# A change to a kernel

A Trainium2 kernel in Tile. Each change is traced through the code before it is run; then its result is given, and at the end why.

## The inputs

From the reference program:

~~~python
D_MODEL = 1024
BATCH = 1
SEQ = 1024
DEPTH = 1
RET_HEADS = 4
RET_DK = 256
RET_DV = 512
RET_CHUNK = 128
RET_QK_W = RET_HEADS * RET_DK
RET_V_W = RET_HEADS * RET_DV
ATT_GROUPS = ((128, 1), (512, 4), (2048, 16))
N_ATT_GROUPS = len(ATT_GROUPS)
ATT_HEADS_PER_GROUP = 4
ATT_HEAD_DIM = 128
ATT_GROUP_W = ATT_HEADS_PER_GROUP * ATT_HEAD_DIM
N_ATT_HEADS = N_ATT_GROUPS * ATT_HEADS_PER_GROUP
REL_BUCKETS = 32
REL_MAX_DIST = 2048
D_FF = 4 * D_MODEL
N_BRANCHES = 2
RMS_EPS = 1e-6
GN_EPS = 1e-5
ROPE_BASE = 10000.0
IN_SIZES = ([RET_QK_W, RET_QK_W, RET_V_W, RET_V_W]
            + [ATT_GROUP_W] * (3 * N_ATT_GROUPS)
            + [D_MODEL] * N_BRANCHES)
IN_COLS = sum(IN_SIZES)
IN_OFFSETS = [sum(IN_SIZES[:i + 1]) for i in range(len(IN_SIZES) - 1)]
kernel_name = "hybrid_retention_dilated_attn_block"
_drawn_inputs = setup_inputs
def setup_inputs(seed: int = 0) -> dict:
    key = jax.random.key(seed)
    ks = jax.random.split(key, 18)
    nrm = jax.random.normal
    f32 = jnp.float32
    return {
        "x": nrm(ks[0], (BATCH, SEQ, D_MODEL), f32),
        "c": nrm(ks[1], (BATCH, D_MODEL), f32),
        "w_ada": nrm(ks[2], (DEPTH, D_MODEL, 6 * D_MODEL), f32) * D_MODEL ** -0.5,
        "b_ada": nrm(ks[3], (DEPTH, 6 * D_MODEL), f32) * 0.02,
        "norm1_g": 1.0 + 0.02 * nrm(ks[4], (DEPTH, D_MODEL), f32),
        "w_in": nrm(ks[5], (DEPTH, D_MODEL, IN_COLS), f32) * D_MODEL ** -0.5,
        "rel_bias": nrm(ks[6], (REL_BUCKETS, N_ATT_HEADS), f32) * 0.5,
        "ret_gn_g": 1.0 + 0.02 * nrm(ks[7], (DEPTH, RET_V_W), f32),
        "ret_gn_b": 0.02 * nrm(ks[8], (DEPTH, RET_V_W), f32),
        "w_ret_out": nrm(ks[9], (DEPTH, RET_V_W, D_MODEL), f32) * RET_V_W ** -0.5,
        "w_att_out": nrm(ks[10], (DEPTH, ATT_GROUP_W, D_MODEL), f32) * ATT_GROUP_W ** -0.5,
        "w_o": nrm(ks[11], (DEPTH, D_MODEL, D_MODEL), f32) * D_MODEL ** -0.5,
        "norm2_g": 1.0 + 0.02 * nrm(ks[12], (DEPTH, D_MODEL), f32),
        "w_ff1": nrm(ks[13], (DEPTH, D_MODEL, D_FF), f32) * D_MODEL ** -0.5,
        "w_ff2": nrm(ks[14], (DEPTH, D_FF, D_MODEL), f32) * D_FF ** -0.5,
        "norm_f_g": 1.0 + 0.02 * nrm(ks[15], (D_MODEL,), f32),
    }
def setup_inputs(seed=0):
    import zlib
    import numpy as np
    out = dict(_drawn_inputs(seed))
    spreads = {}
    factors = {'norm1_g': 5.291,
     'ret_gn_g': 21.418,
     'ret_gn_b': 21.525,
     'norm2_g': 13.749,
     'norm_f_g': 21.063,
     'rel_bias': 14.762}
    for name, (base, spread) in spreads.items():
        noise = np.random.default_rng([zlib.crc32(name.encode()), seed]).standard_normal(out[name].shape)
        drawn = base * np.exp(spread * noise) if base else spread * noise
        out[name] = __import__('jax').numpy.asarray(drawn.astype(out[name].dtype))
    for name, factor in factors.items():
        out[name] = (out[name] * factor).astype(out[name].dtype)
    return out
~~~

## The kernel

This version passes the check below. Parts that the changes do not touch are left out, as marked.

~~~python
import itertools
import math
from contextlib import ExitStack
import numpy as np
import concourse.bass as bass
import concourse.tile as tile
from concourse import mybir
from concourse._compat import with_exitstack
F32 = mybir.dt.float32
F32R = mybir.dt.float32r
AF = mybir.ActivationFunctionType
ALU = mybir.AluOpType
AX = mybir.AxisListType
P = 128
D = 1024
S = 1024
NK = D // P
H = 4
C = 128
NC = S // C
# ... lines 21 to 34 left out
CS_ONE = 140
# ... lines 36 to 62 left out
                raw = self.pool.tile([P, 1024], F32, tag="raw", name=f"raw{i}")
# ... lines 64 to 107 left out
def block_kernel(ctx, tc, io, stop=None, dbg=None):
# ... lines 109 to 113 left out
    cst = ctx.enter_context(tc.tile_pool(name="cst", bufs=1))
    wraw = ctx.enter_context(tc.tile_pool(name="wraw", bufs=3))
    whl = ctx.enter_context(tc.tile_pool(name="whl", bufs=3))
# ... lines 117 to 128 left out
    def ps_s(name, shape=(P, 512)):
        return PS["p"].tile(list(shape), F32, tag="s", bufs=PS["n"], name=name)
    vec = cst.tile([P, VC_W], F32, name="vec")
    ct = cst.tile([P, CS_W], F32, name="ct")
    mods = cst.tile([P, 48], F32, name="mods")
# ... lines 134 to 141 left out
    ones = ct[:, CS_ONE:CS_ONE + 1]
    mhalf = ct[:, CS_MH:CS_MH + 8]
    SH1, SC1, G1, SH2, SC2, G2 = (8 * i for i in range(6))
# ... lines 145 to 152 left out
    def mm3(outs, w, xs, first, last, skip=False):
        wh, wl = w
        for o, (xh, xl) in zip(outs, xs):
            nc.tensor.matmul(o, wl, xh, start=first, stop=False, skip_group_check=skip)
        for o, (xh, xl) in zip(outs, xs):
            nc.tensor.matmul(o, wh, xl, start=False, stop=False, skip_group_check=skip)
        for o, (xh, xl) in zip(outs, xs):
            nc.tensor.matmul(o, wh, xh, start=False, stop=last, skip_group_check=skip)
# ... lines 161 to 165 left out
    class Blocks:
# ... lines 167 to 184 left out
                    src = {"11": b11, "12": b12, "22": b22}[n]
                kind = self.slots.pop(0)
                t = self.place(kind, f"{self.name}w{q}{n}")
                nc.scalar.copy(t[:, :512], src)
                self.flush()
                self.low = q, n, t, src
                self.w[q, n] = t, kind
        def flush(self):
            if self.low:
                _, _, t, src = self.low
                self.low = None
                nc.vector.tensor_sub(t[:, 512:], src, fv(t[:, :512]))
        def mm(self, q, n, ms=range(4)):
            if self.low and self.low[:2] == (q, n):
                self.flush()
            bank = BANK[n]
            ps = self.ps.setdefault(q, [None] * 4)
            if ps[bank] is None:
                ps[bank] = ps_s(f"{self.name}p{q}{bank}")
            t, kind = self.w[q, n]
            for m in ms:
                mm3([ps[bank]], (t[:, m * P:m * P + P], t[:, 512 + m * P:512 + m * P + P]), [self.x[OPERAND[n], m]],
                    m == 0 and n not in ("12", "s4", "22"), m == 3, True)
            if ms[-1] == 3 and self.kept(kind):
                self.slots.append(kind)
        def post(self, q, n):
            a, d, b, c = self.ps[q]
            if n == "11":
                self.t[q] = self.temps(f"{self.name}t{q}")
                nc.scalar.copy(self.t[q][0], a)
                return
            u, v = self.t[q]
            if n == "s2":
                nc.vector.tensor_sub(u, u, b)
                nc.vector.tensor_sub(v, c, u)
                self.out(q, "22", v, d)
            elif n == "12":
                self.out(q, "11", a)
            elif n == "22":
                self.out(q, "21", c, u)
            elif n == "s4":
                self.out(q, "12", u, d)
        def run(self, items, sums, before=lambda q, n: None, after=lambda q, n: None, ahead=()):
            items_ahead = lambda i: i + 1 < len(items) and items[i + 1][1] in ahead
            for i, (q, n) in enumerate(items):
                before(q, n)
                self.mm(q, n)
                if n in ahead:
                    self.post(q, n)
                while sums and len(self.slots) > 1:
                    self.prep(sums.pop(0))
                if not items_ahead(i):
                    self.flush()
                if n not in ahead:
                    self.post(q, n)
                after(q, n)
    r0 = ExitStack()
    right0 = r0.enter_context(tc.tile_pool(name="right0", bufs=1, side="right"))
    cb = right0.tile([P, 1024], F32, name="cb")
    hpool_ctx = ExitStack()
    hpool = hpool_ctx.enter_context(tc.tile_pool(name="hpool", bufs=1))
    hh = [hpool.tile([P, S], F32R, name=f"hh{k}") for k in range(NK)]
    hl = [hpool.tile([P, S], F32R, name=f"hl{k}") for k in range(NK)]
    def halves(h, l):
        return [(h[:, :512], l[:, :512]), (h[:, 512:], l[:, 512:])]
    hx = [halves(hh[k], hl[k]) for k in range(NK)]
    decay = right0.tile([P, H * C], F32, name="decay")
    cs = right0.tile([P, 2, S], F32, name="cossin")
    x_ctx = ExitStack()
    xpool = x_ctx.enter_context(tc.tile_pool(name="xpool", bufs=1, reuse_waits="tile"))
    def x4(name, dt=F32):
        return xpool.tile([P, 1024], dt, tag="x", bufs=26, name=name)
    xt = [x4(f"xt{k}") for k in range(NK)]
    rb1 = x4("rb1")
    onehot = [x4("onehot0"), x4("onehot1")]
    rows = [x4("rows"), onehot[1][:, 384:]]
    brow_d = [dram.tile([12, 384], F32, name=f"browd{g}") for g in range(3)]
    bias_d = [[dram.tile([P, 384], F32, name=f"biasd{g}_{a}") for a in range(4)] for g in range(3)]
    early = {}
    def early_load(k):
# ... lines 265 to 271 stand in the diff
        for b in range(nb):
            nc.tensor.matmul(ss[:, b:b + 1], acc[:, b * P:(b + 1) * P], ones, start=True, stop=True)
        if meanwhile:
            meanwhile()
        return rstd_of(ss[:, :nb], name, pool)
    def rstd_of(ss, name, pool):
        nb = ss.shape[1]
        rs = pool.tile([P, 8], F32, tag="rs", bufs=2, name=name + "rs")
        nc.vector.tensor_scalar(rs[:, :nb], ss, 1.0 / D, RMS_EPS, op0=ALU.mult, op1=ALU.add)
        nc.gpsimd.tensor_tensor(rs[:, :nb], rs[:, :nb], mhalf[:, :nb], op=ALU.pow)
        return rs
    def rstd_bcast(rs, b0, nb, name):
        rb = ps_s(name + "rb")
        for b in range(nb):
            nc.tensor.matmul(rb[:, b * P:(b + 1) * P], rs[:, b0 + b:b0 + b + 1].to_broadcast([P, P]),
                             ident, start=True, stop=True)
        return rb[:, :nb * P]
# ... lines 289 to 295 stand in the diff
    def startup(issue, prepare, limits):
        limits = iter(limits)
        first["release"] = lambda: issue(next(limits))
        crow, orow = x4("crow")[:1], x4("orow")[:1, :P]
# ... lines 300 to 328 stand in the diff
        first["rb"] = [rstd_bcast(rs, 4 * j, 4, f"n1{j}") for j in range(2)]
        prepare(1)
# ... lines 331 to 339 stand in the diff
        r = bias_cut(rows, g)[:12]
        nc.scalar.copy(r, ps)
    def bias_out(g):
        nc.sync.dma_start(brow_d[g], bias_cut(rows, g)[:12])
        for a in range(4):
            src = brow_d[g][4 * g + a:4 * g + a + 1]
            nc.sync.dma_start(bias_d[g][a], src.to_broadcast([P, 384]))
    def mod1(k, parts=(SC1, SH1)):
        for i in parts:
# ... lines 349 to 354 stand in the diff
                                           accum_out=mods[:, i:i + 1])
            nc.vector.tensor_add(mods[:, i:i + 1], mods[:, i:i + 1], vec[:, VC_BADA + i:VC_BADA + i + 1])
        return prep
    def mod_load(i):
        return io["w_ada"][i], mod_prep(i)
    def h1_mods(k):
        sh = mods[:, SH1 + k:SH1 + k + 1]
        nc.vector.tensor_add(sh, sh, vec[:, VC_BADA + SH1 + k:VC_BADA + SH1 + k + 1])
        nc.vector.scalar_tensor_tensor(a1[:, k:k + 1], mods[:, SC1 + k:SC1 + k + 1], bs1[:, k:k + 1],
                                       vec[:, VC_N1 + k:VC_N1 + k + 1], op0=ALU.add, op1=ALU.mult)
    def h1_scale(k, j=None):
        ts = slice(0, S) if j is None else slice(512 * j, 512 * j + 512)
        t = xt[k][:, ts]
        nc.vector.scalar_tensor_tensor(t, t, a1[:, k:k + 1], rb1 if j is None else first["rb"][j],
                                       op0=ALU.mult, op1=ALU.mult)
        nc.scalar.activation(hh[k][:, ts], t, AF.Identity, bias=mods[:, SH1 + k:SH1 + k + 1])
    def h1_low(k):
        nc.vector.scalar_tensor_tensor(hl[k], xt[k], mods[:, SH1 + k:SH1 + k + 1], fv(hh[k]),
                                       op0=ALU.add, op1=ALU.subtract)
    def proj_mm(ps, w, ks=range(NK)):
        outs = ps if isinstance(ps, list) else [ps[:, 0, :], ps[:, 1, :]]
        for k in ks:
            mm3(outs, wk(w, k), hx[k], k == 0, k == NK - 1)
    def proj_gen(ps, w):
        for k in range(NK):
            proj_mm(ps, w, [k])
            yield
    def at(gen, n, call):
        for i, _ in enumerate(gen):
            if i == n:
                call()
            yield
    def drain(gen):
        for _ in gen:
            pass
    def weave(main, n, fill, m, lag=0, rest=True):
        done = 0
        for i, _ in enumerate(main):
            while i >= lag and done * (n - lag) < (i + 1 - lag) * m:
                next(fill, None)
                done += 1
        if rest:
            drain(fill)
    ret_ctx = ExitStack()
    R = {}
    def open_ret():
        x_ctx.close()
        R["p"] = ret_ctx.enter_context(tc.tile_pool(name="ret", bufs=1, reuse_waits="tile"))
        R["state"] = R["p"].tile([P, 2, DV], F32, name="state")
        R["sh"] = R["p"].tile([P, 2, DV], F32R, name="stateh")
        R["sl"] = R["p"].tile([P, 2, DV], F32R, name="statel")
    def etile(name, dt=F32):
        return R["p"].tile([P, 1024], dt, tag="E", bufs=12, name=name)
    y_d = dram.tile([P, 4, 8, 512], F32, name="y")
    yt_d = {n: dram.tile([P, 8, 512], F32, name=f"y{n}") for n in ("t1", "t2", "t3", "t4")}
    YB = ("11", "12", "21", "22")
    WN = ("11", "12", "22", "s1", "s2", "s3", "s4")
    wv_d = {n: [dram.tile([P, 1024], F32, name=f"wrv{n}{j}") for j in range(4)] for n in WN}
    ws_d = {n: [dram.tile([P, 1024], F32, name=f"wro{n}{j}") for j in range(4)] for n in WN}
    WB = {"s1": 2, "s3": 2, "11": 0, "12": 1, "22": 3}
    copies = [(d, src, n, j) for d, src in ((wv_d, "w_rv"), (ws_d, "w_ret_out"))
              for ns in (("s1", "s3"), ("11",), ("12",), ("22",)) for j in range(4) for n in ns]
    def copy_block():
        if copies:
            d, src, n, j = copies.pop(0)
            nc.sync.dma_start(d[n][j], io[src][WB[n], j])
            if n == "s3":
                quarter_sums(d, io[src], j)
    def quarter_sums(d, src, j):
        s1, s2, s3, s4 = (d[f"s{i}"][j] for i in (1, 2, 3, 4))
        def add(out, x):
            nc.gpsimd.dma_start(out, x, accum_op=ALU.add, max_dma_last_dim=8192)
        add(s1, src[3, j])
        add(s3, src[0, j])
        nc.gpsimd.dma_start(s2, s1)
        add(s2, src[0, j])
        nc.gpsimd.dma_start(s4, s2)
        add(s4, src[1, j])
    def dma_sum(out, x, y):
        flat = lambda t: t.rearrange("p a b -> p (a b)").rearrange("p (a b) -> p a b", b=2048)
# ... lines 435 to 447 left out
    NG = H * NC
    qk_d = [dram.tile([P, 4, S], F32, name=f"qkd{h}") for h in range(H)]
    v_d = [dram.tile([P, NC, 2, DV], F32, name=f"vd{h}") for h in range(H)]
    def fetch(i):
        h, c = divmod(i, NC)
# ... lines 453 to 479 left out
    def s_kt(i):
        p = R["p"]
        g = i
        h, c = divmod(g, NC)
        t = hd["j", g]
        ps = ps_s(f"sT{h}{c}")
        for i in range(2):
            nc.tensor.matmul(ps[:, :2 * C], t[:, 0, 2 + i, :], t[:, :, i, :], start=i == 0, stop=False,
                             skip_group_check=True)
            nc.tensor.matmul(ps[:, :C], t[:, 1, 2 + i, :], t[:, 0, i, :], start=False, stop=i == 1,
                             skip_group_check=True)
        pk = ps_s(f"kT{h}{c}", (P, 2, P)) if c < NC - 1 else None
# ... lines 492 to 510 left out
    def on_T(h, c):
        po = ps_s(f"oT{h}{c}", (P, 4, P))
        on = hd["o", h, c]
        if c == 0:
            hd["on", h] = [etile(f"on{h}{e}") for e in range(4)]
# ... lines 516 to 530 left out
    def chunk(h, c, ahead, w=None):
        p = R["p"]
        g = NC * h + c
# ... lines 534 to 544 left out
        if c < NC - 1:
            kh, kl = hd["k", g]
            for i in range(2):
                kv = ps_s(f"kv{h}{c}{i}")
# ... lines 549 to 552 left out
        for i, kv in enumerate(kvs):
            if c == 0:
                nc.vector.tensor_copy(st[:, i, :], kv)
            else:
                nc.vector.scalar_tensor_tensor(st[:, i, :], st[:, i, :], float(GAMMA[h] ** C), kv,
                                               op0=ALU.mult, op1=ALU.add)
        ahead(2)
        if g + 1 < NG:
            s_kt(g + 1)
        po = ps_s(f"o{h}{c}")
        if c > 0:
            t = hd["j", g]
            for i in range(2):
                mm3([po], (t[:, 0, i, :], t[:, 1, i, :]), [(sh[:, i, :], sl[:, i, :])], i == 0, False)
        mm3([po], hd["s", g], [(vh, vl)], c == 0, True)
        if c < NC - 1:
            for i in range(2):
                nc.scalar.copy(sh[:, i, :], st[:, i, :])
                nc.vector.tensor_sub(sl[:, i, :], st[:, i, :], fv(sh[:, i, :]))
        if g + 2 < NG:
            jit_qk(g + 2)
        if g > 0:
            on_T(*divmod(g - 1, NC))
        if g > 0:
            proj_mm(hd["rgp"], hd["rgw"], ks[2:])
        bn = p.tile([P, 6], F32, tag="bn", bufs=2, name=f"bn{h}{c}")
        ba = p.tile([P, 2], F32, tag="ba", bufs=2, name=f"ba{h}{c}")
        gr = p.tile([P, 1], F32, tag="gr", bufs=2, name=f"gr{h}{c}")
        nc.vector.bn_stats(bn, po)
        nc.vector.bn_aggr(ba, bn)
        nc.vector.tensor_scalar(gr, ba[:, 1:2], ct[:, CS_QD2 + h:CS_QD2 + h + 1], GN_EPS, op0=ALU.mult, op1=ALU.add)
        nc.gpsimd.tensor_tensor(gr, gr, mhalf[:, 0:1], op=ALU.pow)
        nc.vector.tensor_mul(gr, gr, ct[:, CS_QD + h:CS_QD + h + 1])
        on = p.tile([P, DV], F32, tag="on", bufs=1, name=f"onm{h}{c}")
        nc.vector.tensor_scalar(on, po, ba[:, 0:1], gr, op0=ALU.subtract, op1=ALU.mult)
        hd["o", h, c] = on
        if c % 2 == 1:
            hd["srg", h, c // 2] = etile(f"srg{h}{c // 2}")
            nc.scalar.activation(hd["srg", h, c // 2], flat(hd["rgp"]), AF.Silu)
        if h > 0 and c < 4:
            u_final(h - 1, (c,))
    def wsplit(ap):
        return ap, split_w
    va_d = [dram.tile([S, 512], F32, name=f"vad{g}") for g in range(3)]
    aq_d = {(p, g, a): dram.tile([P, S], F32, name=f"aqd{p}{g}{a}") for p in range(2) for g in range(3) for a in range(2)}
    h12_d = [dram.tile([P, 2, 512], F32, name=f"h12d{m}") for m in range(4)]
    av = {}
    def av_k(g, k, w):
        ws = slice((k % 2) * 512, (k % 2) * 512 + 512)
        if k == 0:
            av[g] = [ps_s(f"av{g}{c}") for c in range(NC)]
        if g == 0:
            parts = ((hh, 0), (hl, 0), (hh, 1)) if k == 0 else ((hh, 1), (hh, 0), (hl, 0))
            groups = (parts[:1], parts[1:2], parts[2:]) if k == 0 else (parts[:2], parts[2:])
        else:
            parts = ((hh, 1), (hh, 0), (hl, 0))
            groups = (parts,)
        for group in groups:
            for c in range(NC):
                for x, j in group:
                    nc.tensor.matmul(av[g][c], x[k][:, c * C:(c + 1) * C], w[j][:, ws], start=k == 0 and (x, j) == parts[0],
                                     stop=k == NK - 1 and (x, j) == parts[2], skip_group_check=True)
        for c in range(NC) if k == NK - 1 else ():
            if c % 2 == 0:
                t = x4(f"avo{g}{c}")
            o = t[:, DV * (c % 2):DV * (c % 2) + DV]
            nc.scalar.copy(o, av[g][c])
            nc.sync.dma_start(va_d[g][c * C:(c + 1) * C], o)
    def split_first(raw):
        hi = whl.tile([P, 1024], F32R, tag="wh", name=raw.name + "h")
        lo = whl.tile([P, 1024], F32R, tag="wl", name=raw.name + "l")
        nc.scalar.copy(hi, raw)
        first["lows"].append(lambda: nc.vector.tensor_sub(lo, raw, fv(hi)))
        return hi, lo
    split_first.weight = True
    def av_first(kk):
        def body(ahead, w):
            for k in (2 * kk, 2 * kk + 1):
                if k == 0:
                    for j, rb in enumerate(first["rb"]):
# ... lines 633 to 638 stand in the diff
                    if first["lows"]:
# ... lines 640 to 652 stand in the diff
                if k == 4:
                    for g in range(3):
                        bias_out(g)
                if k == NK - 1:
                    ahead(1)
                    if first["lows"]:
                        first["lows"].pop(0)()
                    nc.sync.dma_start(cs, io["cossin"])
                    nc.sync.dma_start(decay, io["decay"])
        return body
    XA = {}
    for m in range(4):
        XA["11", m] = hh[2 * m][:, :512], hl[2 * m][:, :512]
        XA["21", m] = hh[2 * m + 1][:, :512], hl[2 * m + 1][:, :512]
        XA["22", m] = hh[2 * m + 1][:, 512:], hl[2 * m + 1][:, 512:]
        XA["t4", m] = hh[2 * m][:, 512:], hl[2 * m][:, 512:]
    def sums_of_h(name):
        low = None
        for m in range(4):
            k = 2 * m + 1
            e, o = xt[2 * m], xt[k]
            e0, e1, o0, o1 = e[:, :512], e[:, 512:], o[:, :512], o[:, 512:]
            sh = mods[:, SH1 + k:SH1 + k + 1]
            if name == "t1":
                r = e0
                nc.vector.tensor_sub(r, e0, e1)
            elif name == "t3":
                r = e1
                nc.vector.scalar_tensor_tensor(r, e1, dsh1[:, m:m + 1], o1, op0=ALU.add, op1=ALU.subtract)
            elif name == "t2":
                r = o1
                nc.vector.scalar_tensor_tensor(r, o1, sh, e0, op0=ALU.add, op1=ALU.add)
            else:
                r = o0
                nc.vector.scalar_tensor_tensor(r, o0, sh, o1, op0=ALU.add, op1=ALU.subtract)
            if name != "t4":
                t = x4(f"xa{name}{m}", F32R)
                XA[name, m] = t[:, :512], t[:, 512:]
            if low:
                nc.vector.tensor_sub(low[0], low[1], fv(low[2]))
            hi, lo = XA[name, m]
            nc.scalar.copy(hi, r)
            low = lo, r, hi
        nc.vector.tensor_sub(low[0], low[1], fv(low[2]))
    def av_step(g, kk):
        def body(w):
            if (g, kk) == (1, 0):
                for m in range(4):
                    nc.sync.dma_start(h12_d[m][:, 0], fv(hh[2 * m][:, 512:]))
                    nc.sync.dma_start(h12_d[m][:, 1], fv(hl[2 * m][:, 512:]))
                sh = mods[:, SH1:SH1 + NK].rearrange("p (m j) -> p m j", j=2)
                nc.vector.tensor_sub(dsh1, sh[:, :, 0], sh[:, :, 1])
            for k in (2 * kk, 2 * kk + 1):
                av_k(g, k, w)
            if g == 1 and kk < 3:
                sums_of_h(("t1", "t3", "t2")[kk])
            if (g, kk) == (1, 3):
                a_load(0, 1)
                a_load(0, 2)
            if (g, kk) == (2, 1):
                BA.prep((0, "11"), (0, "s1"))
            if (g, kk) == (2, 2):
                a_load(1, 1)
                a_load(1, 2)
                BA.prep((0, "s3"), (0, "s2"))
        return body
    r_pairs = [("r", t, h) for h in range(H) for t in "qk"]
    a_pairs = [("a", g, p) for p in range(2) for g in range(3)]
    g_pairs = [("g", i) for i in range(len(GATES) // 2)]
    PAIRS = [{"r": r_pairs, "a": a_pairs, "g": g_pairs}[i].pop(0) for i in "rargrargrargrargaa"]
    NA = len(PAIRS)
    OA = {}
    def a_load(q, part):
        pair = PAIRS[q]
        src = io[{"g": "w_gate2", "a": "w_aq"}.get(pair[0]) or f"w_r{pair[1]}"]
        i = 2 * pair[1] + pair[2] if pair[0] == "a" else pair[-1]
        if q == 0 or q % 2 == 0 and part == 2:
            r = x4(f"wa{q}{part}")
        else:
            r = wraw.tile([P, 1024], F32, tag="raw", name=f"wa{q}{part}")
        nc.sync.dma_start(r, src[2 * i + part - 1])
        BA.raw[q, part] = r
    def a_place(kind, name):
        return x4(name, F32R) if kind == "x" else whl.tile([P, 1024], F32R, tag=kind, name=name)
    def a_two(name):
        t = x4(name)
# ... lines 739 to 742 left out
    def a_out(q, n, x, y=None):
        pair = PAIRS[q]
        if q not in OA:
            OA[q] = [x4(f"qa{q}{i}") for i in range(2)]
# ... lines 747 to 754 left out
        f = AF.Sigmoid if pair[0] == "g" else AF.Copy
# ... lines 756 to 819 left out
    def v_place(i, part, j):
        name = f"vw{part}{i}{j}"
        return whl.tile([P, 1024], F32R, tag="w" + part, name=name) if i % 3 == 1 and i < 13 else x4(name, F32R)
# ... lines 823 to 827 left out
    def v_w(i, j):
        lo, hi, sign = V["w", i, j], v_place(i, "h", j), float(VPLAN[VSEQ[i][1]][1])
        nc.scalar.activation(hi, fv(lo), AF.Copy, scale=sign)
# ... lines 831 to 838 left out
    def v_mm(i, p):
# ... lines 840 to 842 left out
        if new:
            V["ps", bank, p] = ps_s(f"v{bank}{hp}{p}")
# ... lines 845 to 848 left out
    def v_post(i, p):
        hp, n = VSEQ[i]
        ps = V["ps", VPLAN[n][2], p]
        if n == "11":
            V["r", p] = x4(f"vr{hp}{p}", F32R)
# ... lines 854 to 861 left out
        if n != "s4" and i > len(VSEQ) - 4:
            t = x4(f"vo{i}{p}", F32R).rearrange("p (a b) -> p a b", a=2)
        elif n != "s4":
            t = wraw.tile([P, 2, DV], F32R, tag="raw", name=f"vo{i}{p}")
# ... lines 866 to 911 left out
    for kk in range(4):
        steps.add(av_first(kk), [(io["w_av"][kk], split_first)], manual=True)
    for g in (1, 2):
        for kk in range(4):
            steps.add(av_step(g, kk), [(io["w_av"][4 * g + kk], split_first if (g, kk) == (1, 0) else split_w)])
# ... lines 917 to 920 left out
    for h in range(H):
        for c in range(NC):
            steps.add((lambda h, c: lambda ahead, *w: chunk(h, c, ahead, *w))(h, c),
                      ([wsplit(io["w_rg"][4 * h + c // 2])] if c % 2 == 0 else []) + [mod_load(later_mods[8 * h + c])],
                      manual=True)
    A = {}
# ... lines 927 to 1000 left out
    def scores_gen(pair, g, a):
# ... lines 1002 to 1005 left out
        for bank in SB[g]:
            ps = ps_s(f"sc{pair}{g}{a}{bank[0]}")
# ... lines 1008 to 1032 left out
    def scores_end(pair, g, a):
# ... lines 1034 to 1046 left out
        for blk in range(8):
            v = pslice(g, t, blk)[0]
            nc.scalar.activation(v, v, AF.Exp, bias=ng[:, blk:blk + 1], accum_out=st[:, g, blk, 2 + a:3 + a])
# ... lines 1050 to 1136 left out
    def pv_tr(pair, g, a, bank):
        p, t = A["p"], A["P", g, a]
        pt = ps_s(f"pt{pair}{g}{a}{bank[0]}")
# ... lines 1140 to 1147 left out
    def pv_mm(g, a, bank, pt, acc, seen):
# ... lines 1149 to 1155 left out
        for i, q, k, n in runs:
# ... lines 1157 to 1162 left out
            nc.tensor.matmul(o, v[1], ph[:, cs], start=first, stop=False, skip_group_check=True)
            nc.tensor.matmul(o, v[0], pl[:, cs], start=False, stop=False, skip_group_check=True)
            nc.tensor.matmul(o, v[0], ph[:, cs], start=False, stop=True, skip_group_check=True)
# ... lines 1166 to 1214 left out
    def att_step(pair, i):
        g, a = combos[i]
        def body(*args):
# ... lines 1218 to 1224 left out
            elif pair == 0:
# ... lines 1226 to 1228 left out
                on_T(H - 1, NC - 1)
# ... lines 1230 to 1275 left out
    for pair in range(2):
        for i, (g, a) in enumerate(combos):
            steps.add(att_step(pair, i),
                      [wsplit(io["w_ak"][g * 4 + 2 * pair + a])] +
                      ([(aq_d[pair, *combos[i - 1]], q_prep(pair, *combos[i - 1]))] if i > 0 else []),
                      manual=i == pair == 0)
        for n in range(len(COVER[pair])):
            more = [(aq_d[pair, *combos[-1]], q_prep(pair, *combos[-1]))] if n == 0 else []
            steps.add(cover_step(pair, n), more + [wsplit(io["w_gate"][len(COVER[0]) * pair + n])], manual=n == 2)
# ... lines 1285 to 1303 left out
    steps.add(gate_step, [wsplit(io["w_gate"][len(COVER[0] + COVER[1])])])
    def open_mh():
        hpool_ctx.close()
        G["mh"] = mh_ctx.enter_context(tc.tile_pool(name="mh", bufs=1, reuse_waits="tile"))
        nc.vector.scalar_tensor_tensor(a2, mods[:, SC2:SC2 + NK], 1.0, vec[:, VC_N2:VC_N2 + NK],
                                       op0=ALU.add, op1=ALU.mult)
        G["mp"] = mh_ctx.enter_context(tc.tile_pool(name="mp", bufs=1, reuse_waits="tile"))
        sh = mods[:, SH2:SH2 + NK].rearrange("p (m j) -> p m j", j=2)
# ... lines 1312 to 1352 left out
    def r_x(i, j):
        for m in (2 * j, 2 * j + 1):
            lo, hi, sign = Q["x", i, m], mh(f"rh{i}{m}"), float(RPLAN[RSEQ[i][0]][1])
            nc.scalar.activation(hi, fv(lo), AF.Copy, scale=sign)
# ... lines 1357 to 1391 left out
    def r_mm(i, p):
# ... lines 1393 to 1395 left out
        if new and bank != "c":
            Q["ps", bank, p] = ps_s(f"ro{bank}{p}")
# ... lines 1398 to 1447 left out
    def ret_out(ahead):
        banks(True)
        for p in range(4):
            Q["ps", "c", p] = ps_s(f"roc{p}")
# ... lines 1452 to 1487 left out
    for j in range(4):
        steps.add(att_out_step(j), [wsplit(io["w_att_out"][j])])
    steps.add(ret_out, manual=True)
    def x1_load(f, src=None):
        t = G["p"].tile([P, S], F32, tag="g0", bufs=8, name=f"x1{'r' if src else ''}_{f}")
        nc.sync.dma_start(t, (src or io["xT"])[f])
        G["x1", f] = t
    def norm_acc(x, f, key, pool):
        n = x.shape[1]
        if f == 0:
            acc = pool.tile([P, 512], F32, tag="nacc", bufs=2, name=f"acc{key}")[:, :n]
            nc.scalar.activation(acc, x, AF.Square)
            G["acc", key] = acc
        else:
            sq = pool.tile([P, 512], F32, tag="nsq", bufs=2, name=f"sq{key}{f}")[:, :n]
            nc.scalar.activation(sq, x, AF.Square)
            (nc.vector if f == 7 else nc.gpsimd).tensor_add(G["acc", key], G["acc", key], sq)
    def wo_step(hf, f):
        def body(w):
# ... lines 1507 to 1516 left out
            ps = ps_s(f"wo{hf}{f}")
# ... lines 1518 to 1520 left out
            if hf == 1 and f == 0:
                G["rs"] = rstd_rows(G["acc", "n20"], "n20", G["mp"])
            if hf == 1 and f == 1:
                G["rb"] = rstd_bcast(G["rs"], 0, 4, "n20")
# ... lines 1525 to 1527 left out
            nc.vector.scalar_tensor_tensor(x, ps, mods[:, G1 + f:G1 + f + 1], x, op0=ALU.mult, op1=ALU.add)
# ... lines 1529 to 1536 left out
    def h2_first(ks):
        def low():
            k, t, lo, hi = G.pop("h2low")
            nc.vector.scalar_tensor_tensor(lo, t, mods[:, SH2 + k:SH2 + k + 1], fv(hi), op0=ALU.add, op1=ALU.subtract)
        for k in ks:
# ... lines 1542 to 1544 left out
            nc.scalar.activation(hi, t, AF.Identity, bias=mods[:, SH2 + k:SH2 + k + 1])
# ... lines 1546 to 1551 left out
    for hf in range(2):
        for f in range(8):
            steps.add(wo_step(hf, f), [wsplit(io["w_o"][f])])
# ... lines 1555 to 1560 left out
    def w1_load(q, part):
# ... lines 1562 to 1564 left out
            t = wraw.tile([P, 1024], F32, tag="raw", name=f"w1r{q}{part}")
        else:
            t = G["p"].tile([P, 1024], F32, tag="g0", bufs=8, name=f"w1r{q}{part}")
        nc.sync.dma_start(t, io["w_ff1"][2 * q + part - 1])
        BF.raw[q, part] = t
# ... lines 1570 to 1579 left out
    def f_out(q, n, x, y=None):
# ... lines 1581 to 1589 left out
        nc.scalar.activation(o, o, AF.Square)
# ... lines 1591 to 1612 left out
    def x_split(name, m, src, pool, tag, bufs, k=None):
# ... lines 1614 to 1622 left out
        sh = mods[:, SH2 + k:SH2 + k + 1]
        nc.scalar.activation(hi, src, AF.Identity, bias=sh)
        return lambda: nc.vector.scalar_tensor_tensor(lo, src, sh, fv(hi), op0=ALU.add, op1=ALU.subtract)
    def ff1(ahead):
# ... lines 1627 to 1632 left out
        G["rs"] = rstd_rows(G["acc", "n21"], "n21", G["mp"], lambda: BF.prep((2, "11"), (2, "s1")))
# ... lines 1634 to 1636 left out
        G["rb"] = rstd_bcast(G["rs"], 0, 4, "n21")
# ... lines 1638 to 1664 left out
        def t2(m):
# ... lines 1666 to 1668 left out
            nc.vector.scalar_tensor_tensor(t, t, mods[:, SH2 + k:SH2 + k + 1], t_(2 * m, 0), op0=ALU.add, op1=ALU.add)
# ... lines 1670 to 1680 left out
        def t4(m):
            k = 2 * m + 1
            t = t_(k, 0)
            nc.vector.scalar_tensor_tensor(t, t, mods[:, SH2 + k:SH2 + k + 1], t_(k, 1), op0=ALU.add, op1=ALU.subtract)
# ... lines 1685 to 1735 left out
    def b_raw(c, b, s):
# ... lines 1737 to 1739 left out
        nc.sync.dma_start(t, io["w_ff2s"][(4 * c + ("11", "12", "21", "22").index(b)) * 2 + s])
# ... lines 1741 to 1784 left out
    def b_mm(i, p):
        c, n = SEQ[i]
        bank = PLAN[n][1]
        if n in ("11", "s1", "12"):
            B["ps", bank, p] = ps_s(f"f2{bank}{i}{p}")
# ... lines 1790 to 1793 left out
    def b_post(i, p):
# ... lines 1795 to 1797 left out
        g = mods[:, G2 + f:G2 + f + 1] if sign > 0 else ng2[:, f:f + 1]
        nc.vector.scalar_tensor_tensor(x, B["ps", bank, p], g, x, op0=ALU.mult, op1=ALU.add)
    def second_ahead(n):
        if n == "11":
            nc.vector.tensor_scalar_mul(ng2, mods[:, G2:G2 + NK], -1.0)
# ... lines 1803 to 1853 left out
    def ff2(c, j):
        def body(w):
            xs = [halves(*M["a", 4 * c + k]) for k in range(4)]
            for f in range(2):
                i = 2 * j + f
                ps = [ps_s(f"f2{c}{i}{hf}") for hf in range(2)]
                k4_mm(ps, w, f, xs)
                for hf in range(2):
                    x = G["x1", i][:, 512 * hf:512 * hf + 512]
                    nc.vector.scalar_tensor_tensor(x, ps[hf], mods[:, G2 + i:G2 + i + 1], x, op0=ALU.mult, op1=ALU.add)
# ... lines 1864 to 1875 left out
    def ff2_last(r, j):
        t0, n = RUNS[r]
        hs = slice(t0, t0 + n)
        def body():
            for i in (2 * j, 2 * j + 1):
                ps = ps_s(f"f2l{r}{i}")[:, :n]
# ... lines 1882 to 1885 left out
                nc.vector.scalar_tensor_tensor(x, ps, mods[:, G2 + i:G2 + i + 1], x, op0=ALU.mult, op1=ALU.add)
# ... lines 1887 to 1904 left out
    def fin_rows(r):
        G["rs", r] = rstd_rows(G["acc", f"nf{r}"], f"nf{r}", G["mp"])
    def fin_bcast(r):
        G["rb", r] = rstd_bcast(G["rs", r], 0, RUNS[r][1] // P, f"nf{r}")
    def fin_out(r, tiles):
        t0, n = RUNS[r]
        hs = slice(t0, t0 + n)
        for i in tiles:
# ... lines 1913 to 1917 left out
            if i % 2 == 1:
                nc.sync.dma_start(io["out"][i - 1:i + 1].rearrange("f p t -> p f t")[:, :, hs], o)
# ... lines 1920 to 1930 left out
    for c in range(2 * NS, 7):
        for j in range(4):
            steps.add(ff2(c, j), [wsplit(io["w_ff2"][4 * (c - 2 * NS) + j])] + behind)
            behind = [(a_d[4 * c + 4 + j], a_prep(4 * c + 4 + j))]
    for r in range(3):
        for j in range(4):
            steps.add(ff2_last(r, j), behind + [(io["w_ff2"][28 - 8 * NS + j], last_prep(j))] if r == 0 else [])
            behind = []
    steps.run(startup)
    mh_ctx.close()
    gate_ctx.close()
    right_ctx.close()
    PS["ctx"].close()
def _cols(w):
    k, n = w.shape
    return np.ascontiguousarray(w.reshape(k // P, P, n // P, P).transpose(2, 1, 0, 3)).reshape(n // P, P, -1)
def _pairs(w):
    k, n = w.shape
    t = w.reshape(k // 256, 2, P, n // 256, 2, P).transpose(3, 4, 2, 1, 0, 5)
    return np.ascontiguousarray(t).reshape(n // P, P, -1)
def _k4(w):
    k = w.shape[0]
    t = w.reshape(k // 512, 4, P, 4, 2, P).transpose(0, 3, 2, 4, 1, 5)
    return np.ascontiguousarray(t).reshape(k // 512 * 4, P, 1024)
def _quads(w):
    k = w.shape[0]
    t = w.reshape(k // 1024, 4, 2, P, 2, 2, 2, P).transpose(0, 6, 2, 4, 3, 5, 1, 7)
    return np.ascontiguousarray(t).reshape(-1, P, 1024)
def _blocks(w):
    t = _quads(w).reshape(2, 4, 2, P, 1024).transpose(1, 3, 0, 2, 4)
    return np.ascontiguousarray(t.reshape(4, P, 4, 1024).transpose(0, 2, 1, 3))
def _vblocks(w):
    t = w.reshape(4, 2, P, 2, 2, 512).transpose(4, 1, 2, 3, 0, 5)
    return np.ascontiguousarray(t.reshape(4, P, 4, 1024).transpose(0, 2, 1, 3))
def _vcols(w, width):
    n = w.shape[1] // width
    kk = 1024 // width
    t = w.reshape(NK // kk, kk, P, n, width).transpose(3, 0, 2, 1, 4)
    return np.ascontiguousarray(t).reshape(n * (NK // kk), P, 1024)
def _vec(v):
    return np.asarray(v).reshape(-1, P).T
def _constants():
    f = np.float32
    half = 128
    inv = (f(10000.0) ** (-np.arange(half, dtype=f) / f(half))).astype(f)
    ang = inv[:, None] * np.arange(S, dtype=f)[None, :]
    cossin = np.stack([np.cos(ang), np.sin(ang)], axis=1).astype(f)
    cst = np.zeros((P, CS_W), f)
    decay = np.zeros((P, H * C), f)
    cst[:, CS_ID:CS_ID + P] = np.eye(P, dtype=f)
    i = np.arange(C, dtype=np.float64)
    for h in range(H):
        lg = math.log(GAMMA[h])
        decay[:, h * C:(h + 1) * C] = \
            np.where(i[None, :] >= i[:, None], np.exp(-lg * (i[:, None] + 1)), 0.0) / 16.0
        cst[:, CS_KDEC + h] = np.exp(lg * (C - 1 - i)) / 16.0
        cst[:, CS_QD + h] = np.exp(lg * (i + 1))
        cst[:, CS_QD2 + h] = np.exp(2 * lg * (i + 1))
    cst[:, CS_ONE] = 1.0
    cst[:, CS_MH:CS_MH + 8] = -0.5
    def bucket(d):
        large = 16 + (np.log(np.maximum(d, 1).astype(f) / f(16)) / f(math.log(2048 / 16)) * f(16)).astype(np.int32)
        return np.where(d < 16, d, np.minimum(large, 31))
    onehot = np.zeros((33, 3, 384), f)
    y = np.arange(384)
    m = 255 - y
    for g, (win, dil) in enumerate(GROUPS):
        if g < 2:
            ok, dist = (m >= 0) & (m <= 128), np.clip(m, 0, 128) * dil
        else:
            ok, dist = (m >= 0) & (m <= 127) & (m % 2 == 0), np.clip(m, 0, 127) // 2 * dil
        onehot[bucket(dist), g, y] = 1.0
        onehot[32, g, ~ok] = NEG
    return {"cossin": cossin, "cst": cst, "decay": decay, "onehot": onehot.reshape(33, -1)}
def pack(x, c, w_ada, b_ada, norm1_g, w_in, rel_bias, ret_gn_g, ret_gn_b,
         w_ret_out, w_att_out, w_o, norm2_g, w_ff1, w_ff2, norm_f_g):
    A = np.asarray
    w = A(w_in)[0]
    att = w[:, 6144:10752].reshape(1024, 3, 3, 512)
    gates = lambda js: np.concatenate([w[:, 10752 + P * j:10752 + P * j + P] for j in js], axis=1)
# ... lines 2011 to 2017 stand in the diff
             _vec(A(ret_gn_g)[0]), _vec(A(ret_gn_b)[0])], axis=1)),
        "rel_bias": A(rel_bias),
        "w_rq": _pairs(w[:, 0:1024]),
        "w_rk": _pairs(w[:, 1024:2048]),
        "w_rv": _vblocks(w[:, 2048:4096]),
        "w_rg": _cols(w[:, 4096:6144]),
        "w_aq": _pairs(att[:, :, 0].reshape(1024, 1536)),
        "w_ak": _cols(att[:, :, 1].reshape(1024, 1536)),
        "w_av": _vcols(att[:, :, 2].reshape(1024, 1536), 512),
        "w_gate": _cols(gates(i for c in COVER for i in c)),
        "w_gate2": _pairs(gates(GATES)),
        "w_ret_out": _blocks(A(w_ret_out)[0]),
        "w_att_out": _k4(A(w_att_out)[0]),
        "w_o": _cols(A(w_o)[0]),
        "w_ff1": _pairs(A(w_ff1)[0]),
        "w_ff2": _k4(A(w_ff2)[0, 3072:]),
        "w_ff2s": _quads(A(w_ff2)[0, :3072]),
    }
    a.update(_constants())
    return a
def kernel(**inputs):
    import concourse.bacc as _bacc
    from concourse.bass_utils import run_bass_kernel_spmd as _run
    packed = pack(**inputs)
    nc = _bacc.Bacc("TRN2", target_bir_lowering=False, num_devices=1, dynamic_dma_scratch_size=1024)
    arrays, io = {}, {}
    for name, a in packed.items():
        arrays[f"in_{name}_dram"] = a
        io[name] = nc.dram_tensor(f"in_{name}_dram", a.shape, mybir.dt.from_np(a.dtype), kind="ExternalInput").ap()
    io["out"] = nc.dram_tensor("out_0_dram", (NK, P, S), F32, kind="ExternalOutput").ap()
    with tile.TileContext(nc) as tc:
        block_kernel(tc, io)
    r = _run(nc, [arrays], core_ids=[0])
    out = r.results[0]["out_0_dram"].reshape(D, S)
    return np.ascontiguousarray(out.T).reshape(1, S, D)
~~~

## The check

Each version is built for the chip and then run in the instruction-level simulator with its race detector on. The run must end, and the outputs must be finite and agree with the reference within bounds. A version can fail by a data race, a semaphore race, a deadlock, NaN or inf, wrong values, a read of memory that it has not written, or a refusal by the build. The simulator fills memory that was never written with NaN and refuses most reads of bytes that still belong to an earlier tile. Tile gives a tile its slot at its first write; tiles of one tag take their slots in the order in which the code first writes them, while other ready work may be reordered; a deadlock over slots is found when the kernel is built. The race detector takes semaphore waits and drains, with what follows from them, as order. Queue order serves between TensorE's matmuls and transposes, except in the row-tile case below; on another engine it does not order a compute instruction's write after an earlier compute instruction's read, whatever the distance. It also counts as data races, when nothing orders them, two engines on one PSUM bank and 32-partition quadrant, reads included; two matmuls from different row tiles of one tiling mode into one bank and quadrant; and two Pool instructions in which different Q7 cores both read or both write the same 16 partitions, the cores being counted from each operand's start partition. A wait on an engine's compute instruction covers its earlier compute instructions. Most reads of SBUF or PSUM bytes last written under another tensor's name are refused, padding included.

## Change 1, to the kernel above

~~~diff
--- before.py
+++ after.py
@@ -265,7 +265,6 @@
         for i in (SC1 + k, SH1 + k):
             early[i] = x4(f"em{i}")
             nc.sync.dma_start(early[i], io["w_ada"][i])
-        nc.sync.dma_start(xt[k], io["xT"][k])
     def rstd_rows(acc, name, pool, meanwhile=None):
         nb = acc.shape[1] // P
         ss = ps_s(name + "ss")
@@ -289,7 +288,6 @@
     bs1 = xpool.tile([P, NK], F32, name="bs1")
     rel = xpool.tile([P, 12], F32, name="rel")
     dsh1 = xpool.tile([P, NK // 2], F32, name="dsh1")
-    ss1 = xpool.tile([P, NK], F32, name="ss1")
     first = {"lows": []}
     def bias_cut(t, g):
         return t[0][:, 384 * g:384 * g + 384] if g < 2 else t[1][:, :384]
@@ -300,29 +298,33 @@
         nc.vector.memset(rel[32:33], 1.0)
         nc.vector.memset(orow, 1.0)
         nc.sync.dma_start(crow, io["c"])
-        xn = [x4(f"xn{b}") for b in range(NC)]
-        for b in range(NC):
-            nc.sync.dma_start(xn[b], io["x"][b])
-            if b == 1:
+        sq = [x4(f"sq{k}") for k in range(NK)]
+        for k in range(NK):
+            nc.sync.dma_start(xt[k], io["xT"][k])
+            if k == 1:
                 nc.sync.dma_start(rel[:32], io["rel_bias"])
                 for g in range(3):
                     nc.sync.dma_start(bias_cut(onehot, g)[:33], io["onehot"][:, 384 * g:384 * g + 384])
-            if b == 4:
+            if k == 4:
                 nc.sync.dma_start(ct, io["cst"])
                 nc.sync.dma_start(vec, io["vec"])
+        for j in range(2):
+            pc = ps_s(f"pc{j}")
+            nc.tensor.matmul(pc, orow, crow[:, j * 512:(j + 1) * 512], start=True, stop=True)
+            nc.scalar.activation(cb[:, j * 512:(j + 1) * 512], pc, AF.Silu)
+        for g in range(3):
+            bias_rows(g)
+        ss = ps_s("n1ss")
+        for k in range(NK):
+            nc.scalar.activation(sq[k], xt[k], AF.Square)
+            for b in range(NC):
+                nc.tensor.matmul(ss[:, b:b + 1], sq[k][:, b * P:(b + 1) * P], ones, start=k == b == 0,
+                                 stop=k == NK - 1, skip_group_check=True)
         for k in range(NK):
             early_load(k)
             if k in (0, 1, 3):
                 issue((k + 3) // 2)
-        for j in range(2):
-            pc = ps_s(f"pc{j}")
-            nc.tensor.matmul(pc, orow, crow[:, j * 512:(j + 1) * 512], start=True, stop=True)
-            nc.scalar.activation(cb[:, j * 512:(j + 1) * 512], pc, AF.Silu)
-        for b in range(NC):
-            nc.scalar.activation(xn[b], xn[b], AF.Square, accum_out=ss1[:, b:b + 1])
-        for g in range(3):
-            bias_rows(g)
-        rs = rstd_of(ss1, "n1", xpool)
+        rs = rstd_of(ss[:, :NC], "n1", xpool)
         mod1(0)
         nc.vector.tensor_scalar_add(bs1, vec[:, VC_BADA + SC1:VC_BADA + SC1 + NK], 1.0)
         h1_mods(0)
@@ -331,9 +333,10 @@
         for j in range(2):
             h1_scale(0, j)
         mod1(1, (SC1,))
+        shift1(1)
         h1_low(0)
         first["lows"].pop(0)()
-        mod1(1, (SH1,))
+        shift1_sum(1)
     def bias_rows(g):
         ps = ps_s(f"pb{g}")[:12, :384]
         nc.tensor.matmul(ps, rel[:33], bias_cut(onehot, g)[:33], start=True, stop=True)
@@ -349,6 +352,12 @@
             i += k
             t = early[i]
             nc.vector.scalar_tensor_tensor(t, t, 1.0, cb, op0=ALU.mult, op1=ALU.mult, accum_out=mods[:, i:i + 1])
+    def shift1(k):
+        t = early[SH1 + k]
+        nc.gpsimd.tensor_mul(t, t, cb)
+    def shift1_sum(k):
+        t = early[SH1 + k]
+        nc.scalar.activation(t, t, AF.Copy, accum_out=mods[:, SH1 + k:SH1 + k + 1])
     def mod_prep(i):
         def prep(raw):
             nc.vector.scalar_tensor_tensor(raw, raw, 1.0, cb, op0=ALU.mult, op1=ALU.mult,
@@ -633,6 +642,8 @@
                         nc.scalar.copy(rb1[:, 512 * j:512 * j + 512], rb)
                 if k % 2 == 0:
                     ahead(1)
+                if k + 2 < NK:
+                    shift1(k + 2)
                 if k + 1 < NK:
                     h1_mods(k + 1)
                     h1_scale(k + 1)
@@ -640,13 +651,14 @@
                         first["lows"].pop(0)()
                         h1_low(k + 1)
                         if k + 2 < NK:
-                            mod1(k + 2)
+                            mod1(k + 2, (SC1,))
                     elif k + 2 < NK:
                         mod1(k + 2, (SC1,))
                         h1_low(k + 1)
-                        mod1(k + 2, (SH1,))
                     else:
                         h1_low(k + 1)
+                if k + 2 < NK:
+                    shift1_sum(k + 2)
                 av_k(0, k, w)
                 if k == 3:
                     first["release"]()
@@ -2011,7 +2023,6 @@
     a = {
         "xT": np.ascontiguousarray(A(x)[0].T).reshape(NK, P, S),
         "c": A(c).reshape(1, D),
-        "x": A(x)[0].reshape(NC, P, D),
         "w_ada": np.ascontiguousarray(A(w_ada)[0].T).reshape(48, P, D),
         "vec": np.ascontiguousarray(np.concatenate(
             [_vec(A(norm1_g)[0]), _vec(A(norm2_g)[0]), _vec(A(norm_f_g)), _vec(A(b_ada)[0]),
~~~

### Trace

1. The hunks, in order.
- `early_load`: the `xt[k]` load leaves; the two `em{i}` loads (tag "x") stay.
- `ss1` ([P,8] in xpool) is removed.
- `startup`: `xn[0..7]` become `sq[0..7]` (tag "x"); `xt[k]` is loaded first; `pc{j}` and `bias_rows` move ahead of the `em` loads; a new PSUM tile `n1ss` (tag "s") takes 64 one-column matmuls; `rstd_of` reads `ss[:, :8]`.
- End of `startup`: `mod1(1,(SH1,))` becomes `shift1(1)` and `shift1_sum(1)`.
- New helpers: `shift1` (GpSimd in-place multiply by `cb`), `shift1_sum` (ScalarE Copy, accumulator into `mods[:, SH1+k]`).
- `av_first`: SH1 for k+2 goes through the two helpers.
- `pack`: input "x" is dropped.

2. Does `n1ss` hold the same sums as `ss1`? `xT[k]` has features 128k..128k+127 on partitions and tokens along the free axis. `matmul(ss[:, b:b+1], sq[k][:, b*P:(b+1)*P], ones)` computes lhsT.T @ rhs: output partition p is token 128b+p, summed over 128 features. Over k=0..7 that is all 1024 features. The old `ss1[p, b]` was the sum over `x[b][p, :]`, token 128b+p. The layouts agree, and `rstd_of` scales by 1/D as before.

3. Do eight column groups in one bank corrupt each other? `start=k == b == 0` is true only for (0,0). The Trainium skill, "PSUM — Partial Sum Buffer", states that a `first_mm` matmul clears the bits over the whole bank in the quadrants written, and that later groups on disjoint columns find clear bits and overwrite.
- (0,0): M=128, so bits clear in all four quadrants; column 0 is overwritten.
- (0,1)..(0,7): bit clear, overwrite, bit set.
- (3,4): bit set, add.
- (7,7): add, stop.

No other matmul targets this bank while the tile lives, and `skip_group_check=True` is passed. All 64 run on TensorE in one row tile (K=128 from partition 0), so queue order serves. This closes on the single `start`.

4. Are the operands legal? `sq[k]` and `ones` are F32 SBUF, the output is F32 PSUM, one column; `rstd_rows` has the same operand forms, and `matmul` loads fp32 weights itself. `rstd_of` reads PSUM with `nc.vector.tensor_scalar`, one PSUM input, columns 0..7, all written at k=0. Its GpSimd `pow` touches only `rs` and `mhalf` in SBUF. `ones` is part of `ct`, whose load at k==4 precedes the matmuls in program order, so Tile draws the edge.

5. Moved reads. `bias_rows(g)` reads `rel[:33]` and `onehot[:33]`: the memset of `rel[32:33]` and the loads at k==1 come earlier. `pc` reads `orow` and `crow`, written above. The Square reads `xt[k]` after its load. `cb` is complete before `mod1(0)` and `shift1(1)`. No read precedes its writer. The printed lines hold no other use of `io["x"]` or `ss1`.

6. PSUM slots. Tag "s" first writes are now pc0, pc1, pb0, pb1, pb2, n1ss, n10rb, n11rb, then `av0{0..7}`. The value `PS["n"]` is left out; eight `av` tiles live together, so it is at least 8. n1ss is released by the `tensor_scalar`, the rb tiles after `h1_scale(0,j)` and the copies to `rb1`, all written before `av_k(0,0)`. The extra tile cannot block.

7. Tag "x" has 26 slots; can the new first-write order deadlock? Order: orow 1, crow 2, xt0 3, xt1 4, onehot0 5, onehot1 6, xt2..xt7 7–12, rows 13, sq0..sq7 14–21, then em pairs: k=0 takes 22–23, k=1 24–25, k=2 26–27. From 27 on, a write needs a release.
- orow, crow: freed by the `pc` matmuls.
- onehot0: freed by pb1.
- sq0..7: freed by the n1ss matmuls.

That is 11 slots, none depending on an em load. They serve writes 27–37: the second em of k=2 and the ten of k=3..7, 1+10 = 11. `rb1` is write 38. It needs one more release, and the em pair of k=0 is freed by `mod1(0)`, which needs only `cb` and em loads 22–23. Long-lived tiles are xt 8, rows, onehot1 and rb1, 11 in all, as in the old version. The sync queue may stall at em write 27, but everything TensorE and ScalarE need to release sq and pb was queued before it. No cycle forms.

8. Do the weight loads sit behind a blocked em load? `issue(1)`, `issue(2)`, `issue(3)` follow k=0, 1, 3. Writes 27–29 ahead of `issue(3)` need only orow, crow and onehot0. The body of `issue` is left out; its loads use tag "raw".

9. Is every SH1 column written once, before `h1_mods` adds the bias?
- k'=0: `mod1(0)`, both parts.
- k'=1: `shift1(1)`, `shift1_sum(1)`; `h1_mods(1)` runs at loop k=0.
- Loop k=0: `shift1(2)`, SC1+2 by either branch, `shift1_sum(2)`; `h1_mods(2)` at k=1.
- k=3: index 5, consumed at k=4.
- k=5: index 7, consumed at k=6.
- k=6, 7: `k + 2 < NK` is false, nothing issued.

Both branches under k+1<NK keep `mod1(k + 2, (SC1,))`. Each column 0..7 of SH1 and SC1 has one writer, then one bias add.

10. Value of the shift. The old form was (t·1.0)·cb summed along 1024 elements; the new one is t·cb on GpSimd in fp32, then a Copy with accumulator. The Trainium skill, "ScalarE activation tables: per-element evaluation and per-set limits", states that the accumulator output adds the fp32 results along the free dimension. Only summation order differs. Could the accumulator carry over between instructions? The removed code issued eight consecutive `activation(..., accum_out=ss1[:, b:b+1])` calls, each yielding its own sum, so each call starts afresh. Copy with `accum_out` is a new pairing; the same section states that the accumulator output works the same whichever table is read, and Copy here carries no bias operand.

11. Pool rule. `tensor_mul(t, t, cb)` uses partitions 0..127 from partition 0 in every operand, so core c always handles partitions 16c..16c+15. Successive `shift1` calls all read `cb` with that mapping, and the neighbouring `pow` reads `rs` and `mhalf` likewise. No two different cores meet on the same 16 partitions.

12. Cross-engine order on `mods` and `t`. ScalarE writes `mods[:, SH1+k+2]` while VectorE updates column SH1+k+1 and writes SC1+k+2, and ScalarE reads SH1+k+1 as bias: distinct columns. For one column the chain is em load, GpSimd multiply, ScalarE Copy, VectorE add, each a tracked dependency on a tile. The removed `xn` Squares carried no wait that another tile relied on. `sq` tiles take fresh slots 14–21.

13. Space: tag "x" stays 26 × 4096 bytes; `ss1` goes. Nothing grows.

14. Weighing. No fault follows from the printed lines. The riskiest new access is the shared-bank accumulation, closed by `start=k == b == 0` with disjoint columns. Next come the slot count of step 7, which balances at 11 releases, and the Copy with accumulator. The version is expected to pass.

Verdict before the run: it passes the check (chance of passing: 82 in 100).

### Result

The version passed the check. It also gave the right result on a Trainium2 chip.

## Why change 1 passed

A near version deadlocked:

~~~text
DeadlockException: Deadlock detected!
Tile sq0_333 (needed by I-334, InstActivation from kernel.py::323) is waiting for a slot of tag 'x' of pool 'xpool' (bufs=26); all of that tag's slots are held by em0_281, em10_291, em11_295, em12_301, em13_305, em14_309, em15_313, em1_287, em2_293, em3_297, em4_303, em5_307, em6_311, em7_315, em8_279, em9_285, onehot1_117, rows_118, xt0_107, xt1_108, xt2_109, xt3_110, xt4_111, xt5_112, xt6_113, xt7_114.
Tile raw3_589 (needed by I-590, InstDMACopy from kernel.py::65) is waiting for a slot of tag 'raw' of pool 'wraw' (bufs=3); all of that tag's slots are held by raw0_283, raw1_289, raw2_299.
[cut]
~~~

From that version to this one:

~~~diff
--- before.py
+++ after.py
@@ -299,4 +299,5 @@
         nc.vector.memset(orow, 1.0)
         nc.sync.dma_start(crow, io["c"])
+        sq = [x4(f"sq{k}") for k in range(NK)]
         for k in range(NK):
             nc.sync.dma_start(xt[k], io["xT"][k])
@@ -308,8 +309,4 @@
                 nc.sync.dma_start(ct, io["cst"])
                 nc.sync.dma_start(vec, io["vec"])
-        for k in range(NK):
-            early_load(k)
-            if k in (0, 1, 3):
-                issue((k + 3) // 2)
         for j in range(2):
             pc = ps_s(f"pc{j}")
@@ -320,9 +317,12 @@
         ss = ps_s("n1ss")
         for k in range(NK):
-            sq = x4(f"sq{k}")
-            nc.scalar.activation(sq, xt[k], AF.Square)
+            nc.scalar.activation(sq[k], xt[k], AF.Square)
             for b in range(NC):
-                nc.tensor.matmul(ss[:, b:b + 1], sq[:, b * P:(b + 1) * P], ones, start=k == b == 0,
+                nc.tensor.matmul(ss[:, b:b + 1], sq[k][:, b * P:(b + 1) * P], ones, start=k == b == 0,
                                  stop=k == NK - 1, skip_group_check=True)
+        for k in range(NK):
+            early_load(k)
+            if k in (0, 1, 3):
+                issue((k + 3) // 2)
         rs = rstd_of(ss[:, :NC], "n1", xpool)
         mod1(0)
~~~

The weak point was the slot order of tag "x" (`bufs=26`). Tile assigns a slot at a tile's first write, in the code's write order within a tag. That rule comes from the check, and the message confirms it.

In the near version the `early_load` loop stood before the Square loop. The sixteen `em` tiles, `xt0`..`xt7`, `onehot1` and `rows` then held 16+8+2 = 26 slots, the list in the message, and `sq0_333`, needed by I-334, waited for a slot. No holder could leave. The first `em` reader, `mod1(0)`, is written after `rstd_of`, which needs every `sq`. By its operands `mod1(0)` needs only `cb` and its two `em` tiles, yet the message lists `em0_281` and `em8_279` as holders, so it had not run ahead; the printed lines do not show why. The `xt` tiles, `rows` and `onehot1` are last read much later. The waiting `raw3_589` is likely a consequence.

Here the Square loop precedes `early_load(k)`. `sq[0]`..`sq[7]` take writes 14–21 and are freed by the `n1ss` matmuls, which need no `em` tile. With `orow`, `crow` and `onehot0`, 11 releases cover writes 27–37. Creating the `sq` list earlier is inert by the slot rule; no run isolates it.

The shared bank holds through `start=k == b == 0` on disjoint columns, the idiom in the Trainium skill, "PSUM — Partial Sum Buffer". The chip run agrees.

The trace in hindsight. Step 7 decided it: 13 writes precede `sq`, and 11 releases cover writes 27–37.

Step 7's count of 11 long-lived tiles stands, as does its comparison with the old version. Its remark that `mod1(0)` needs only `cb` and its `em` loads holds for the operands, but the near version shows that this alone did not free the pair; here `rstd_of`, written ahead of it, waits for no `em` tile. Step 6 inferred `PS["n"]` of at least 8 from the eight live `av` tiles; the value itself is left out. Step 8 rested on the left-out body of `issue`.

The simulator pass and the chip run settle Copy with `accum_out` (step 10) and the single `start` (step 3).

To carry over. When a change adds tiles to a shared pool tag or reorders their first writes, number the first writes against `bufs`. For each write beyond the limit, name a release that does not depend on that write.
